# A change to a kernel

A Trainium2 kernel in Tile. Each change is traced through the code before it is run; then its result is given, and at the end why.

## The inputs

From the reference program:

~~~python
D_MODEL = 2048
BATCH = 1
SEQ = 256
DEPTH = 1
MOBA_HEADS = 8
MOBA_HEAD_DIM = 128
MOBA_WIDTH = MOBA_HEADS * MOBA_HEAD_DIM
MOBA_BLOCK = 256
MOBA_TOPK = 3
MOBA_Q_CHUNK = 64
PARTIAL_ROPE_DIM = MOBA_HEAD_DIM // 4
MLA_HEADS = 8
MLA_NOPE_DIM = 128
MLA_ROPE_DIM = 64
MLA_V_DIM = 128
MLA_Q_RANK = 512
MLA_KV_RANK = 256
MLA_WIDTH = MLA_HEADS * MLA_V_DIM
MLA_Q_BLOCK = 128
ROPE_THETA = 500000.0
D_FF = -(-8 * D_MODEL // (3 * 256)) * 256
EPS = 1e-6
N_BRANCHES = 2
IN_SIZES = (MOBA_WIDTH, MOBA_WIDTH, MOBA_WIDTH, MLA_Q_RANK, MLA_KV_RANK, MLA_ROPE_DIM, N_BRANCHES * D_MODEL)
IN_COLS = sum(IN_SIZES)
GLA_HEADS = 4
GLA_DK = 128
GLA_DV = 256
GLA_RANK = 16
GLA_TAU = 16.0
GLA_CHUNK = 64
DIFF_HEADS = 4
DIFF_DQK = 128
DIFF_DV = 2 * DIFF_DQK
Q_BLOCK = 128
D_FF_2 = 5632
CONV_W = 3
GLA_QK = GLA_HEADS * GLA_DK
GLA_V = GLA_HEADS * GLA_DV
DIFF_QK = DIFF_HEADS * 2 * DIFF_DQK
DIFF_V = DIFF_HEADS * DIFF_DV
MIX_WIDTH = GLA_V + DIFF_V
IN_COLS_2 = sum(IN_SPLITS)
def setup_inputs(seed=0):
    out = dict(first_inputs(seed))
    for name, value in second_inputs(seed + 1).items():
        if name != "x":
            out[name + "_2"] = value
    return out
def setup_inputs(seed=0):
    import zlib
    import numpy as np
    out = dict(_drawn_inputs(seed))
    spreads = {}
    factors = {'attn_norm': 5.311,
     'q_norm': 8.0,
     'kv_norm': 8.0,
     'b_alpha_2': 2.754,
     'lambda_q1_2': 8.0,
     'conv_b_2': 4.983,
     'ffn_norm': 8.0}
    for name, (base, spread) in spreads.items():
        noise = np.random.default_rng([zlib.crc32(name.encode()), seed]).standard_normal(out[name].shape)
        drawn = base * np.exp(spread * noise) if base else spread * noise
        out[name] = __import__('jax').numpy.asarray(drawn.astype(out[name].dtype))
    for name, factor in factors.items():
        out[name] = (out[name] * factor).astype(out[name].dtype)
    return out
~~~

## The kernel

This version passes the check below. Parts that the changes do not touch are left out, as marked.

~~~python
import math
from contextlib import ExitStack
import numpy as np
import concourse.bass as bass
import concourse.tile as tile
from concourse import mybir
F32 = mybir.dt.float32
F32R = mybir.dt.float32r
I32 = mybir.dt.int32
MASKT = mybir.dt.int8
AF = mybir.ActivationFunctionType
ALU = mybir.AluOpType
AX = mybir.AxisListType
P = 128
S = 256
D = 2048
KD = D // P
FF = 5632
KF = FF // P
EPS = 1e-6
NEG = -1.0e30
ROPE_THETA = 500000.0
# ... lines 23 to 33 stand in the diff
    return [kts[i:i + 8] for i in range(0, len(kts), 8)]
VA_COLS = ((0, 298), (298, 660), (660, 1024))
DV_COLS = ((0, 330), (330, 676), (676, 1024))
OPS = ("B11", "B22", "t1", "t3", "t2", "B21", "t4")
ROLES = {"B11": 0, "B22": 1, "t1": 2, "t3": 3, "t2": 4, "B21": 5, "t4": 6, "std": 7}
EARLY, LATE = (0, 2, 3, 4), (1, 5, 6, 7)
def group_order(npairs, rest, lead=0):
    rest, out = list(rest)[lead:], list(rest)[:lead]
    for c in range(0, npairs, 2):
# ... lines 43 to 49 stand in the diff
def weight_plan():
    plan, orders = [], {}
    def unit(key, *segs):
        plan.append((key, segs))
    def group(key, w, kts, ranges):
        for c, ch in enumerate(_chunks(kts)):
            unit(key + (c,), (w, ch, ranges))
    def agroup(key, w, ranges):
        for c in range(4):
            unit(key + (c,), (w, list(range(4 * c, 4 * c + 4)), ranges))
    def tgroup(key, w, kts, pairs, col, col2=None, lead=0):
        kts = list(kts)
        w1, w2 = (w, w) if isinstance(w, str) else w
        c1 = [(col, col + 512)]
        col2 = col2 or (col + 512 if isinstance(w, str) else col)
        c2 = [(col2, col2 + 512)]
        rest = [k for k in range(len(kts)) if not any(k in p for p in pairs)]
        for c in range(0, len(pairs), 2):
            pp = pairs[c:c + 2]
            ka, kb = [kts[a] for a, _ in pp], [kts[b] for _, b in pp]
            seg = lambda w, kk, c: [(w, [k], c) for k in kk]
            unit(key + ("pair", c, 0), *seg(w1, ka, c1), *seg(w2, kb, c2))
            unit(key + ("pair", c, 1), *seg(w2, ka, c2), *seg(w1, kb, c1))
        for i in range(0, len(rest), 2):
            unit(key + ("std", i), *[x for k in rest[i:i + 2] for x in ((w1, [kts[k]], c1), (w2, [kts[k]], c2))])
        orders[key] = group_order(len(pairs), rest, lead)
    for c in range(8):
        unit(("lat", c), ("w_in", [2 * c, 2 * c + 1], [(3072, 3840)]))
    def uq(u):
        segs = []
        for g in (2 * u, 2 * u + 1):
# ... lines 81 to 84 left out
            segs.append(("w_uq", [0, 1, 2, 3], rr))
# ... lines 86 to 92 left out
    uq(0)
    gate(0)
    uq(1)
    gate(1)
    unit(("kn",), *[("w_ukv", [0, 1], [(256 * h, 256 * h + 128) for h in (2 * g, 2 * g + 1)]) for g in range(4)])
    unit(("vb",), *[("w_ukv", [0, 1], [(256 * h + 128, 256 * h + 256) for h in range(4 * g, 4 * g + 4)])
                    for g in range(2)])
    for j in range(2, 16):
        if j < 10:
            h = j - 2
            perm = ((0, 16), (32, 48), (16, 32), (48, 128))
            group(("qk", h), "w_in", range(16), [(o + 128 * h + a, o + 128 * h + b) for o in (0, 1024) for a, b in perm])
        gate(j)
    for j in range(16):
        cr = [(128 * j, 128 * j + 128)]
        unit(("br", j), ("w_branch_a", list(range(8)), cr), ("w_branch_b", list(range(8)), cr))
    for g in range(2):
        tgroup(("out", g), "w_out", range(16), OUT_PAIRS, 1024 * g)
    for p, (i0, n) in enumerate(PARTS):
# ... lines 112 to 118 stand in the diff
        group(("gqk", h), "w_in_2", range(16), [(128 * h, 128 * h + 128), (512 + 128 * h, 640 + 128 * h)])
    for h in range(4):
        group(("dq", h), "w_in_2", range(16), [(3088 + 256 * h, 3344 + 256 * h)])
        group(("dk", h), "w_in_2", range(16), [(4112 + 256 * h, 4368 + 256 * h)])
    for g in range(2):
        agroup(("gv", g), "w_in_2", [(1024 + 512 * g, 1536 + 512 * g)])
    for g in range(4):
        group(("gg", g), "w_in_2", range(16), [(2048 + 256 * g, 2304 + 256 * g)])
    for g in range(2):
        tgroup(("wo", g), "w_o_2", list(range(8, 16)) + list(range(8)), WO_PAIRS, 1024 * g)
    for p, (i0, n) in enumerate(PARTS):
# ... lines 130 to 136 stand in the diff
PLAN, ORDERS = weight_plan()
UNIT_OF = {key: i for i, (key, _) in enumerate(PLAN)}
UNIT_COLS = [sum(len(kts) * _width(rr) for _, kts, rr in segs) for _, segs in PLAN]
def stream():
    out, u, seen = [], 0, set()
    while u < len(PLAN):
        key, n = PLAN[u][0], UNIT_COLS[u]
        of = key[:-2] if "std" in key else key[:-3] if "pair" in key else None
        if of in ORDERS:
            if of not in seen:
                seen.add(of)
                i = 0
                for x in ORDERS[of]:
                    if isinstance(x, int):
                        v = UNIT_OF[of + ("std", i // 2 * 2)]
                        out.append((v, 1024 * (i % 2), 1024 * (i % 2) + 1024))
                        i += 1
                    else:
                        v = UNIT_OF[of + ("pair", x[0], 0)]
                        out.append((x[1], v, UNIT_COLS[v] // 2))
        elif key[0] != "lat":
# ... lines 158 to 213 left out
class Acts:
    def __init__(self, items, n):
        self.items, self.n = items, n
    def __len__(self):
        return self.n
    def __getitem__(self, k):
        return self.items[k]
class Prog:
    PUMP_NS = 2400
    ACTIVE = 2
    def __init__(self, tc, t, dbg=None, stop=None):
        self.tc, self.nc, self.t = tc, tc.nc, t
        self.dbg, self.stop = dbg or {}, stop
        self.urgent, self.active, self.queue = [], [], []
# ... lines 228 to 231 left out
        self.live, self.trb = 0, None
        self.map = list(range(8))
        self.one = None
    def add(self, gen, urgent=False):
        t = Task(gen)
        (self.urgent if urgent else self.queue).append(t)
        return t
    def pump(self):
        while len(self.active) < self.ACTIVE and self.queue:
            self.active.append(self.queue.pop(0))
        for t in self.urgent + self.active:
            t.step()
        self.urgent = [t for t in self.urgent if not t.done]
        self.active = [t for t in self.active if not t.done]
    def finish(self, *tasks):
        while not all(t.done for t in tasks):
            self.pump()
    def finish_all(self):
        while self.urgent or self.active or self.queue:
# ... lines 251 to 273 left out
        return self.psp.tile([P, 512], F32, tag=f"bank{i}", name=tag, bufs=1)
    def tmp(self, tag="tmp", bufs=6):
        return self.ringa.tile([P, S], F32, tag=tag, name=tag, bufs=bufs)
    def load(self, *key):
        u = UNIT_OF[key]
        parts, n = [], 0
        while n < UNIT_COLS[u]:
# ... lines 281 to 283 left out
            parts.append((p[1], p[2], wh, wl))
# ... lines 285 to 311 left out
        return self.wp.tile([P, 1024], F32, tag="raw", name="raw", bufs=6)
    def fetch(self):
# ... lines 314 to 316 left out
        if self.live == 6 and p[0] not in ("t3", "t2", "t4"):
# ... lines 318 to 326 left out
        else:
            op, u, n = p
            parts = self.parts.setdefault(u, {})
            if op == "t1":
                parts["B12"] = get(u + 1, 0, n)
            elif op in ("B11", "B22"):
                parts[op] = get(u, 0 if op == "B11" else n, n if op == "B11" else 2 * n)
            elif op == "B21":
                parts[op] = get(u + 1, n, 2 * n)
            raw = None
        self.raws.append((p, raw))
        return True
    def divide(self):
        p, raw = self.raws.pop(0)
        if isinstance(p[0], int):
            n = p[2] - p[1]
        else:
            op, u, n = p
            parts = self.parts[u]
            to, a, b = {"B11": ("B11", 0, 0), "B22": ("B22", 0, 0), "B21": ("B21", 0, 0), "t1": ("B11", "B11", "B12"),
                        "t3": ("B12", "B12", "B22"), "t2": ("B11", "B11", "B22"), "t4": ("B11", "B11", "B21")}[op]
            raw = parts[to]
            if op == "t2":
# ... lines 350 to 352 left out
        wh, wl = self.high(raw, n)
        self.low_due()
        self.due = (wl, raw, wh, n, p[0])
        self.split.append((p, wh, wl))
    def low_due(self):
        if self.due:
            self.low(*self.due[:4])
            if self.due[4] not in ("B11", "t1", "t2", "B22"):
# ... lines 361 to 364 left out
        wp, bufs = (self.wx, self.wxn) if self.wx and self.nhalf % (4 + self.wxn) >= 4 else (self.wp, 4)
        wh = wp.tile([P, 1024], F32R, tag="wh", name="wh", bufs=bufs)
# ... lines 367 to 372 left out
        wh, wl = self.high(raw, n)
        self.low(wl, raw, wh, n)
        return wh, wl
    def load_unit(self, u, cuts=None, between=None):
# ... lines 377 to 379 left out
        for i, (a, b) in enumerate(zip([0] + cuts, cuts)):
            raw = self.raw(b - a)
            self.nc.sync.dma_start(raw[:, :b - a], self.t["w"][u][:, a:b])
            raws.append((a, b, raw))
# ... lines 384 to 386 left out
    def hl(self, src, scale=None):
        nc = self.nc
        o = self.hlp.tile([P, 2, S], F32R, tag="hl", name="hl", bufs=32)
        if scale is None:
            nc.scalar.activation(o[:, 0, :], src, AF.Copy)
            nc.vector.tensor_tensor(o[:, 1, :], src, o[:, 0, :].bitcast(F32), op=ALU.subtract)
        else:
            nc.scalar.activation(o[:, 0, :], src, AF.Copy, scale=scale)
            nc.vector.scalar_tensor_tensor(o[:, 1, :], src, scale, o[:, 0, :].bitcast(F32),
# ... lines 396 to 399 left out
        wh, wl = w
# ... lines 401 to 420 left out
        nc = self.nc
        accs = [self.bank("acc") for _ in range(2)]
        n = len(xs)
        for c in range(n // per):
            get = get_unit(c)
            for kk in range(per):
                k = c * per + kk
                wh, wl = get(kk * width, width)
                for t in range(2):
                    ts = slice(t * P, t * P + P)
                    xh, xl = xs[k][:, 0, ts], xs[k][:, 1, ts]
                    acc = accs[t][:, :width]
                    nc.tensor.matmul(acc, xh, wh, start=(k == 0), stop=False)
                    nc.tensor.matmul(acc, xh, wl, start=False, stop=False)
                    nc.tensor.matmul(acc, xl, wh, start=False, stop=(k == n - 1))
                    self.tick(655 * width // 512)
        return accs
    def joined(self, a, acc):
        if a is None:
# ... lines 440 to 446 stand in the diff
        b1, b2 = xb[:, 0:P], xb[:, P:]
        nc.vector.tensor_tensor(f[:, 0, :], a2, b2, op=ALU.subtract)
# ... lines 449 to 455 stand in the diff
    def group_t(self, key, xs, cs, pairs, early, late, tasks=()):
        nc = self.nc
        b = {}
        place = lambda r: self.psp.tile([P, 512], F32, tag=f"bank{self.map[ROLES[r]]}", name="q", bufs=1)
        self.one = self.map[ROLES["t2"]]
        left = dict.fromkeys(OPS, 3 * len(pairs))
        std = (("B21", "B22"), ("t4", "std"))
        left["std"] = 0
        for r in std[0] + std[1]:
            left[r] += 3 * (len(xs) - 2 * len(pairs))
        total = dict(left)
        def product(r, x, w):
            if r not in b:
                b[r] = place(r)
            for i, j in ((0, 0), (0, 1), (1, 0)):
                nc.tensor.matmul(b[r], x[i], w[j], start=left[r] == total[r], stop=left[r] == 1)
                left[r] -= 1
                self.tick(229)
        t0, t1 = slice(0, P), slice(P, S)
        cut = lambda x, ts: (x[:, 0, ts], x[:, 1, ts])
        for step in ORDERS[key]:
            p, wh, wl = self.take()
            self.fill()
            if isinstance(step, int):
                assert PLAN[p[0]][0][:len(key)] == key, (key, p)
                for t, ts in enumerate((t0, t1)):
                    for m in (1, 0):
                        product(std[t][m], cut(xs[step], ts), [h[:, 512 * m:512 * m + 512] for h in (wh, wl)])
                continue
            c, op = step
            assert p[0] == op and PLAN[p[1]][0] == key + ("pair", c, 0), (key, p)
            if op == "t2":
                self.finish(*tasks)
            for i, (ka, kb) in enumerate(pairs[c:c + 2]):
                w = [h[:, 512 * i:512 * i + 512] for h in (wh, wl)]
                cmb = lambda m: (cs[c + i][:, 0, m, :], cs[c + i][:, 1, m, :])
                x = {"B11": lambda: cut(xs[ka], t0), "B21": lambda: cut(xs[kb], t0), "B22": lambda: cmb(2),
                     "t4": lambda: cut(xs[kb], t1), "t1": lambda: cmb(0), "t2": lambda: cmb(1),
                     "t3": lambda: cmb(3)}[op]()
                product(op, x, w)
            if op == "t4" and not left["t2"]:
                early(b)
                self.one = self.map[ROLES["t3"]]
        late(b)
        self.map = [self.map[i] for i in EARLY + LATE]
        self.one = self.map[ROLES["t2"]]
    def sums(self, b, to=None):
        nc = self.nc
        e, w, v, c = to or [self.fz.tile([P, 512], F32, tag="ft", name="ft", bufs=4) for _ in range(4)]
        nc.scalar.activation(e, b["B11"], AF.Copy)
        nc.vector.tensor_tensor(v, b["t2"], e, op=ALU.subtract)
        nc.vector.tensor_tensor(w, b["t1"], v, op=ALU.add)
        nc.vector.scalar_tensor_tensor(c, b["t3"], -1.0, w, op0=ALU.mult, op1=ALU.add)
        nc.vector.tensor_tensor(v, b["t3"], v, op=ALU.subtract)
        return [e, w, v, c]
    LATE_OF = ("B21", "B22", "t4", "std")
    LATE_IN = (1, 0, 3, 2)
    def blocks(self, h, g):
        return [h[t][:, 1024 * g + 512 * m:1024 * g + 512 * m + 512] for t in range(2) for m in range(2)]
    def residual(self, h, g, new=False):
        nc = self.nc
        at = self.blocks(h, g)
        def early(b):
            if new:
                self.sums(b, at)
                return
            for a, x in zip(at, self.sums(b)):
                nc.vector.tensor_tensor(a, a, x, op=ALU.add)
        def late(b):
            for i in self.LATE_IN:
                nc.vector.tensor_tensor(at[i], b[self.LATE_OF[i]], at[i], op=ALU.add)
        return early, late
    def squares(self, src, ss):
        sq = self.fz.tile([P, 512], F32, tag="sq", name="sq", bufs=1)
        self.nc.scalar.activation(sq, src, AF.Square, accum_out=ss)
    def mean_of(self, ss):
        m = self.small()
# ... lines 533 to 539 stand in the diff
        for _ in range(wait):
            yield
        for i in range(0, n, 2):
            b = self.bank("tr")
            for j in range(2):
                for t in range(2):
                    o = 256 * j + 128 * t
                    self.nc.tensor.transpose(b[:, o:o + P], src[t][:, (i + j) * P:(i + j + 1) * P], self.cst("ident"))
            for j in range(2):
                done(i + j, b[:, 256 * j:256 * j + 256])
            yield
    def sum_halves(self, acc, out=None):
        nc = self.nc
        e = self.tmp("ev", 3)
        nc.scalar.activation(e, acc[:, S:], AF.Copy)
        if out is None:
            out = self.tmp()
        nc.vector.tensor_tensor(out, acc[:, :S], e, op=ALU.add)
        return out
    def evac(self, acc, out, rB, scale=None):
        t = self.sum_halves(acc)
        if scale is None:
            self.nc.vector.tensor_tensor(out, t, rB, op=ALU.mult)
        else:
            self.nc.vector.scalar_tensor_tensor(out, t, scale, rB, op0=ALU.mult, op1=ALU.mult)
# ... lines 565 to 569 left out
    def square(self, src, scale=1.0):
        sq = self.tmp("sq", 2)
        self.nc.scalar.activation(sq, src, AF.Square, scale=scale)
        return sq
    def stat_add(self, acc, src, scale=1.0):
        if acc is None:
            acc = self.tmp("ssq", 2)
            self.nc.scalar.activation(acc, src, AF.Square, scale=scale)
            return acc
        sq = self.square(src, scale)
# ... lines 580 to 610 left out
    def norm(self, res, acc, n, wait=0):
        for _ in range(wait):
            yield
        res.r = self.rsqrt(self.mean_eps(self.stat_sum([acc])[:, 0:2], n))
        yield
        yield
        res.B = self.bcast(res.r)
    def scores(self, pairs, scale, slope=1.0):
# ... lines 619 to 626 left out
        nc.vector.scalar_tensor_tensor(s, b[:, :384], scale, self.amask, op0=ALU.mult, op1=ALU.add)
        nm, l, rl = self.small(), self.small(), self.small()
        tiles = ((0, 128), (128, 384))
# ... lines 630 to 633 left out
        for t, (a, e) in enumerate(tiles):
            nc.scalar.activation(s[:, a:e], s[:, a:e], AF.Exp, scale=slope, bias=nm[:, t:t + 1],
# ... lines 636 to 650 left out
    def softmax_head(self, pairs, scale, v, out):
        nc = self.nc
        p, rl = self.scores(pairs(), scale)
# ... lines 654 to 662 left out
        out.append(self.hl(b[:, :S]))
# ... lines 664 to 666 left out
    def rope_tables(self):
# ... lines 668 to 672 left out
        sn, cs = self.p1.tile([P, 2, S], F32, name="sn"), self.p1.tile([P, 2, S], F32, name="cs")
# ... lines 674 to 696 left out
        nc.scalar.activation(cs, kk, AF.Sin)
        for i in range(2):
            nc.vector.tensor_scalar(sn[:, i, :], sn[:, i, :], self.cst("sgn", i, i + 1), None, op0=ALU.mult)
        self.sn, self.cs = sn, cs
    def rope_mla(self, x, out):
# ... lines 702 to 707 left out
        nc.vector.tensor_tensor(out, x, self.cs[:, 0, :], op=ALU.mult)
        nc.vector.tensor_tensor(out, out, sw, op=ALU.add)
    def rope_moba(self, qk):
# ... lines 711 to 716 left out
        nc.vector.tensor_tensor(qk[0:64], qk[0:64], bc(self.cs), op=ALU.mult)
        nc.vector.tensor_tensor(qk[0:64], qk[0:64], sw, op=ALU.add)
    def block1_mix(self):
# ... lines 720 to 722 left out
        def load_x(c):
            raw = self.hlp.tile([P, 2, S], F32R, tag="hl", name="x", bufs=32).bitcast(F32)
            nc.sync.dma_start(raw, self.t["xT"][:, 2 * c * S:2 * (c + 1) * S].rearrange("p (k t) -> p k t", k=2))
            for k in range(2):
                xs.append(raw[:, k, :])
# ... lines 728 to 731 left out
        for c in range(8):
# ... lines 733 to 740 left out
            for k in kts:
                xh.append(self.hl(xs[k], self.col("attn_norm", k)))
            for k in (kts if c < 6 else range(12, KD) if c == 6 else ()):
                ss = self.stat_add(ss, xs[k])
            if c == 6:
                tx = self.add(self.norm(nx, ss, D), urgent=True)
# ... lines 747 to 752 left out
        def latents(accs, gain):
            hs, st = [], None
            for i, acc in enumerate(accs):
                c = self.evac(acc, self.tmp(), nx.B)
                hs.append(self.hl(c, self.col(gain, i)))
# ... lines 758 to 761 left out
        tq = self.add(self.norm(nq, st, 512, 5), urgent=True)
        ckv, st = latents(accs[4:], "kv_norm")
        tkv = self.add(self.norm(nkv, st, 256, 6), urgent=True)
        vb, va = [[], []], [[t1k("v") for _ in range(4)] for _ in range(2)]
        kr = t1k("kr")
        def va_group(g):
# ... lines 768 to 771 left out
            if g == 0:
                kt = t1k("krt").rearrange("p (t c) -> p t c", t=2)
                for t in range(2):
                    nc.scalar.activation(kt[:, t, :].rearrange("p (i c) -> p i c", i=2),
                                         accs[t][:, 0:64].unsqueeze(1).broadcast_to([P, 2, 64]),
                                         AF.Copy, scale=nx.r[:, t:t + 1])
                self.add(rope_key(kt), urgent=True)
            while a < b:
                e = min(b, (a // S + 1) * S)
                for t in range(2):
                    nc.scalar.activation(va[t][a // S][:, a % S:a % S + e - a], accs[t][:, o:o + e - a], AF.Copy,
                                         scale=nx.r[:, t:t + 1])
# ... lines 784 to 795 left out
        def v_out(dst, accs, r):
            for i in range(2):
                for t in range(2):
                    v = t1k("v")
                    nc.scalar.activation(v, accs[t][:, i * S:(i + 1) * S], AF.Copy, scale=r[:, t:t + 1])
                    dst[t].append(v)
        qn, qr, kn = [], [], []
        def uq(u):
            get = self.load("uq", u)
            for gg in range(2):
# ... lines 806 to 809 left out
                for m in range(2):
                    if u < 2:
                        qn.append(self.evac(accs[m], t1k("qn"), nq.B))
                    else:
                        q0, q1 = t1k("qr0"), t1k("qr")
                        self.evac(accs[m], q0, nq.B)
                        ropes.append(self.add(self.rope_mla(q0, q1)))
                        qr.append(q1)
        def ukv():
            get = self.load("kn")
            for g in range(4):
# ... lines 821 to 824 left out
                for m in range(2):
                    kn.append(self.evac(accs[m], t1k("kn"), nkv.B))
# ... lines 827 to 835 left out
        def gate_group(j):
            accs = self.group_w(("gate", j), xh)
            gates.append([self.evac(accs[m], t1k("gate"), nx.B) for m in range(2)])
        yb, ya, gates = [], [], []
# ... lines 840 to 867 left out
        for j in range(2, 16):
            if j < 10:
                qk_group(j - 2)
            gate_group(j)
        self.finish_all()
        mixed, cm = [], []
        for j in range(16):
            get = self.load("br", j)
            za, zb = gates[j]
            for z in (za, zb):
                nc.scalar.activation(z, z, AF.Sigmoid)
            accs = [self.bank("acc") for _ in range(2)]
            for m, ys in enumerate((ya, yb)):
                for k in range(8):
                    self.mm_w(accs[m], get(1024 * m + 128 * k, 128), ys[k], k == 0, k == 7)
            for m, z in enumerate((za, zb)):
                t = self.sum_halves(accs[m])
                nc.vector.tensor_tensor(z, t, z, op=ALU.mult)
            nc.vector.tensor_tensor(za, za, zb, op=ALU.add)
# ... lines 887 to 893 stand in the diff
        h = [self.hp.tile([P, D], F32, name=f"h{t}") for t in range(2)]
        for t in range(2):
            nc.scalar.dma_start(h[t], self.t["xtok"][:, t * D:(t + 1) * D])
        hn, cs, xg = [], [], {}
        ss = self.ring.tile([P, 2, 4], F32, name="ss", tag="ss", bufs=4)
        def done(j, src):
            hn.append(self.hl(src, self.col("ffn_norm", j)))
            for i, p in enumerate(GU_PAIRS):
                if j in p:
                    x = self.tmp("xg", 3)
                    nc.scalar.activation(x, src, AF.Copy, scale=self.col("ffn_norm", j))
                    xg[j] = x
                    if all(k in xg for k in p):
                        cs.append(self.combos(xg[p[0]], xg[p[1]], self.fz))
        task = None
        for g in range(2):
            early, late = self.residual(h, g)
            self.group_t(("out", g), mixed, cm, OUT_PAIRS, early, late, [task] if task else ())
            for i, a in enumerate(self.blocks(h, g)):
                self.squares(a, ss[:, i // 2, 2 * g + i % 2:2 * g + i % 2 + 1])
            src = [h[t][:, 1024 * g:1024 * g + 1024] for t in range(2)]
            task = self.add(self.turned(src, 8, (lambda g: lambda i, x: done(8 * g + i, x))(g), 2), urgent=True)
        nh = Norm()
        nh.r = self.rsqrt(self.mean_of(ss))
        return h, Acts(hn, KD), cs, nh, task
    def block1_ffn(self, h, hn, cs, nh, th):
        nc = self.nc
# ... lines 921 to 955 stand in the diff
            for g in range(2):
                if last and g:
# ... lines 958 to 964 stand in the diff
                    for i, a in enumerate(self.blocks(h, g)):
                        at = slice(2 * g + i % 2, 2 * g + i % 2 + 1)
                        self.squares(a, sa[:, i // 2, at])
                        nc.vector.tensor_tensor(a, a, gain[:, 512 * (i % 2):512 * (i % 2) + 512], op=ALU.mult)
                        self.squares(a, sb[:, i // 2, at])
                    def done(i, s, g=g):
                        x2.append(self.hl(s, self.col("attn_pre_norm_2", 8 * g + i)))
                    t0 = self.add(self.turned(src, 8, done, 2), urgent=True)
        self.look, self.ahead = 2, False
        self.fill()
        self.one, self.trb = None, (self.nbank + 7) % 8
        n1, n12 = Norm(), Norm()
        n1.r = self.rsqrt(self.mean_of(sa))
        r1sq, ms, m2 = self.small(), self.small(), self.small()
        nc.vector.tensor_tensor(r1sq, n1.r, n1.r, op=ALU.mult)
        nc.vector.reduce_sum(m2, sb, axis=AX.X)
        nc.vector.scalar_tensor_tensor(ms, m2, 1.0 / D, r1sq, op0=ALU.mult, op1=ALU.mult)
        nc.vector.tensor_scalar(ms, ms, EPS, None, op0=ALU.add)
        n12.r = self.small()
        nc.vector.tensor_tensor(n12.r, n1.r, self.rsqrt(ms), op=ALU.mult)
        def factors():
            while not t0.done:
                yield
            n12.B = self.bcast(n12.r)
        return Acts(x2, KD), n1, n12, t0, self.add(factors(), urgent=True)
# ... lines 990 to 1003 left out
    def block2_mix(self, x, nr, tx, tr):
# ... lines 1005 to 1028 left out
        def decay(ga, bT):
# ... lines 1030 to 1042 left out
            for tt in range(2):
                z = self.bank("ms")
                zs.append(z)
# ... lines 1046 to 1049 left out
            nc.scalar.activation(e, e, AF.Exp, scale=-1.0)
# ... lines 1051 to 1060 left out
        def v_group(key, dst, g):
            accs = self.group_a(lambda c: self.load(key, g, c), x, 4)
            self.finish(tr)
            for t in range(2):
                nc.scalar.activation(dst[t][:, 512 * g:512 * g + 512], accs[t], AF.Copy, scale=nr.r[:, t:t + 1])
# ... lines 1066 to 1068 left out
        for g, (a, b) in enumerate(DV_COLS):
# ... lines 1070 to 1073 left out
            for t in range(2):
                if g == 0:
                    nc.scalar.activation(ga[:, t, :], accs[t][:, 0:16], AF.Copy, scale=nr.r[:, t:t + 1])
                nc.scalar.activation(dv[t][:, a:b], accs[t][:, o:n], AF.Copy, scale=nr.r[:, t:t + 1])
# ... lines 1078 to 1098 left out
        def gla_level(n):
# ... lines 1100 to 1131 left out
            nc.scalar.activation(lo, lo, AF.Exp, scale=-1.0)
# ... lines 1133 to 1139 left out
        yd, yg, cw = [], [], []
        def diff(h, q, k):
            yield
            slope = 2.0 ** (-8.0 * (h + 1) / 4)
            p1, rl1 = self.scores(((q[:, 0, :], k[:, 0, :]),), 128.0 ** -0.5 / slope, slope)
            yield
            p2, rl2 = self.scores(((q[:, 1, :], k[:, 1, :]),), 128.0 ** -0.5 / slope, slope)
            ml = self.small()
            nc.vector.tensor_scalar(ml, rl2, lam, None, op0=ALU.mult)
            for t, (a, e) in enumerate(((0, 128), (128, 384))):
                nc.vector.tensor_scalar(p2[:, a:e], p2[:, a:e], ml[:, t:t + 1], None, op0=ALU.mult)
                nc.vector.scalar_tensor_tensor(p1[:, a:e], p1[:, a:e], rl1[:, t:t + 1], p2[:, a:e],
                                               op0=ALU.mult, op1=ALU.subtract)
            yield
            yield
            yield
            pT = self.transp(p1)
            yield
            b = self.bank("ms")
            for d in range(2):
                o = 256 * h + 128 * d
                self.pv(b[:, d * S:(d + 1) * S], dv[0][:, o:o + P], dv[1][:, o:o + P], pT[:, :S], pT[:, S:])
# ... lines 1162 to 1168 stand in the diff
            accs = self.group_w((("dq", "dk")[i % 2], i // 2), x)
            t = pair("dqk")
            for m in range(2):
                self.evac(accs[m], t[:, m, :], nr.B)
            self.add(gla_level(i))
            if i % 2:
                self.add(diff(i // 2, q, t))
            q = t
        gv = [m4("gv") for _ in range(2)]
        v_group("gv", gv, 0)
        v_group("gv", gv, 1)
        gg = self.colt[:, COL_OFF["gla_norm_2"]:COL_OFF["gla_norm_2"] + 2]
        def gla_out(g, go):
            b = self.bank("ms")
            for d in range(2):
                o = 256 * g + 128 * d
                self.pv(b[:, d * S:(d + 1) * S], gv[0][:, o:o + P], gv[1][:, o:o + P], AC[:, g, :], A1[:, g, :])
            yield from self.head_norm(b, gg, go)
        gos = [pair("go") for _ in range(4)]
        tasks = [self.add(gla_out(g, gos[g])) for g in range(4)]
        for g in range(4):
            accs = self.group_w(("gg", g), x)
            zs = []
            for m in range(2):
                z = self.tmp("aux", 5)
                self.evac(accs[m], z, nr.B)
                nc.scalar.activation(z, z, AF.Silu)
                zs.append(z)
            self.finish(tasks[g])
            for m in range(2):
                nc.vector.tensor_tensor(zs[m], gos[g][:, m, :], zs[m], op=ALU.mult)
                yg.append(self.hl(zs[m]))
        self.finish_all()
        return yd + yg, cw
    def block2_out(self, ys, cw, h, n1):
# ... lines 1204 to 1206 left out
        for t in range(2):
            nc.scalar.activation(h[t], h[t], AF.Copy, scale=n1.r[:, t:t + 1])
        self.look, self.ahead = 3, True
        for g in range(2):
            gain = self.row(1, g)
            early, late = self.residual(m, g, new=True)
            self.group_t(("wo", g), ys, cw, WO_PAIRS, early, late)
            at = self.blocks(m, g)
            for i in self.LATE_IN:
                self.squares(at[i], ss[:, i // 2, 2 * g + i % 2:2 * g + i % 2 + 1])
            if g:
                r = self.rsqrt(self.mean_of(ss))
                self.keep_warm(14)
            for i in range(4):
                nc.vector.tensor_tensor(at[i], at[i], gain[:, 512 * (i % 2):512 * (i % 2) + 512], op=ALU.mult)
        xn, cs, xg = [], [], {}
        def done(j, src):
            xn.append(self.hl(src, self.col("ffn_pre_norm_2", j)))
            for p in FI_PAIRS:
                if j in p:
# ... lines 1227 to 1233 stand in the diff
                for t in range(2):
                    nc.vector.scalar_tensor_tensor(h[t][:, at], m[t][:, at], r[:, t:t + 1], h[t][:, at],
                                                   op0=ALU.mult, op1=ALU.add)
                for t in range(2):
                    self.squares(h[t][:, at], sx[:, t, c:c + 1])
                yield from self.turned([h[t][:, at] for t in range(2)], 4, lambda i, x: done(4 * c + i, x), 0)
            nx.r = self.rsqrt(self.mean_of(sx))
        nx = Norm()
        task = self.add(operand(), urgent=True)
        while len(xn) < 2:
            task.step()
        return Acts(xn, KD), cs, nx, task
    def block2_ffn(self, h, xn, cs, nx, tx):
        nc = self.nc
        f = self.m
        self.look = 4
        ss = self.ring.tile([P, 2, 4], F32, name="ss", tag="ss", bufs=4)
        def gated(g, res, acts, ca):
            for i in (0, 2, 1, 3):
                nc.scalar.activation(res[i], res[i], AF.Copy, scale=nx.r[:, i // 2:i // 2 + 1])
            yield
            yield
            ys = {}
            for i in range(4):
                b = self.bank("tr")
                for m in range(2):
                    for t in range(2):
                        o = 256 * m + 128 * t
                        nc.tensor.transpose(b[:, o:o + P], res[2 * t + m][:, P * i:P * i + P], self.cst("ident"))
                au = self.tail.tile([P, 512], F32, tag="au", name="au", bufs=2)
                nc.scalar.activation(au, b, AF.Copy)
                a, u = au[:, :S], au[:, S:]
                j = 4 * g + i
                y = self.tail.tile([P, S], F32, tag="y", name="y", bufs=4)
                nc.scalar.activation(y, a, AF.Identity, scale=self.col("conv_w_2", 88 + j), bias=self.col("conv_b_2", j))
                nc.vector.scalar_tensor_tensor(y[:, 1:], a[:, :S - 1], self.col("conv_w_2", 44 + j), y[:, 1:],
                                               op0=ALU.mult, op1=ALU.add)
                nc.vector.scalar_tensor_tensor(y[:, 2:], a[:, :S - 2], self.col("conv_w_2", j), y[:, 2:],
                                               op0=ALU.mult, op1=ALU.add)
                nc.scalar.activation(y, y, AF.Gelu_apprx_tanh)
                nc.vector.tensor_tensor(y, u, y, op=ALU.mult)
# ... lines 1275 to 1283 stand in the diff
            acts, ca = [], []
            for g in range(i0 // 4, (i0 + n) // 4):
                res = []
                def late(b):
                    for i in (0, 2, 1, 3):
                        nc.vector.tensor_tensor(res[i], b[self.LATE_OF[i]], res[i], op=ALU.add)
                self.group_t(("fi", g), xn, cs, FI_PAIRS, lambda b: res.extend(self.sums(b)), late, [task])
                task = self.add(gated(g, res, acts, ca), urgent=True)
                task.step()
            last = p == len(PARTS) - 1
# ... lines 1294 to 1300 stand in the diff
                        self.squares(at[i], ss[:, i // 2, 2 * g + i % 2:2 * g + i % 2 + 1])
                    if g:
                        r = self.rsqrt(self.mean_of(ss))
                    for i in range(4):
                        nc.vector.tensor_tensor(at[i], at[i], gain[:, 512 * (i % 2):512 * (i % 2) + 512], op=ALU.mult)
        for c in range(4):
            for t in range(2):
                at = slice(512 * c, 512 * c + 512)
                nc.vector.scalar_tensor_tensor(f[t][:, at], f[t][:, at], r[:, t:t + 1], h[t][:, at],
                                               op0=ALU.mult, op1=ALU.add)
                nc.sync.dma_start(self.t["out"][:, t * D + 512 * c:t * D + 512 * c + 512], f[t][:, at])
    def build(self):
        nc, tc, t = self.nc, self.tc, self.t
        with ExitStack() as ctx:
            pool = lambda name, **kw: ctx.enter_context(tc.tile_pool(name=name, bufs=1, **kw))
            cp = pool("cp")
            self.wp = pool("wp")
            self.hlp = pool("hlp")
            self.ring = pool("ring")
# ... lines 1320 to 1329 left out
            self.cb = pool("cb")
            with ExitStack() as c0:
                self.ringa = c0.enter_context(tc.tile_pool(name="ringa", bufs=1))
                with ExitStack() as c1:
                    self.p1 = c1.enter_context(tc.tile_pool(name="p1", bufs=1))
                    self.att = c1.enter_context(tc.tile_pool(name="att1", bufs=1))
                    self.load_mask(0)
                    mixed, cm = self.block1_mix()
                self.hp = ctx.enter_context(tc.tile_pool(name="hp", bufs=1, side="right"))
                with ExitStack() as c2:
                    self.fz = c2.enter_context(tc.tile_pool(name="fz", bufs=1))
                    self.wx, self.wxn = c2.enter_context(tc.tile_pool(name="wx1", bufs=1)), 1
                    h, hn, cs, nh, th = self.block1_out(mixed, cm)
                    x2, n1, n12, tx, tn = self.block1_ffn(h, hn, cs, nh, th)
                with ExitStack() as c3:
# ... lines 1345 to 1347 left out
                    ys, cw = self.block2_mix(x2, n12, tx, tn)
            self.fz = ctx.enter_context(tc.tile_pool(name="fz2", bufs=1))
            self.tail = ctx.enter_context(tc.tile_pool(name="tail", bufs=1))
            self.m = [self.tail.tile([P, D], F32, name=f"m{t}") for t in range(2)]
            self.wx, self.wxn = ctx.enter_context(tc.tile_pool(name="wx", bufs=1)), 1
            xn, cs, nx, tx = self.block2_out(ys, cw, h, n1)
            self.block2_ffn(h, xn, cs, nx, tx)
# ... lines 1355 to 1376 left out
    x = ins["x"].reshape(S, KD, P)
    walpha = np.zeros((64, 512), np.float32)
    walpha[0:16] = ins["w_alpha_up_2"].reshape(16, 512)
    walpha[32] = ins["b_alpha_2"].reshape(512)
    cst, att, masks = constants()
    cols = np.concatenate([ins[n].reshape(c, P).T for n, c in COLS] + [cst], axis=1)
    return {
        "w": w,
        "xT": np.ascontiguousarray(x.transpose(2, 1, 0)).reshape(P, KD * S),
        "pos": ins["positions"].reshape(1, S),
        "cols": np.ascontiguousarray(cols),
        "xtok": np.ascontiguousarray(ins["x"].reshape(2, P, D).transpose(1, 0, 2)).reshape(P, 2 * D),
        "rows": np.stack([ins[n].reshape(D) for n in ("final_norm", "attn_post_norm_2", "ffn_post_norm_2")]),
        "walpha": walpha,
        "att": att,
        "masks": masks,
    }
def unpack(o):
    return np.ascontiguousarray(o.reshape(P, 2, D).transpose(1, 0, 2)).reshape(1, S, D)
# ... lines 1396 to 1402 stand in the diff
        t[name] = nc.dram_tensor(f"in_{name}_dram", a.shape, mybir.dt.from_np(a.dtype), kind="ExternalInput").ap()
    t["out"] = nc.dram_tensor("out_0_dram", (P, KD * S), F32, kind="ExternalOutput").ap()
    with tile.TileContext(nc) as tc:
        Prog(tc, t).build()
    r = _run(nc, [arrays], core_ids=[0])
    return unpack(r.results[0]["out_0_dram"])
~~~

## The check

Each version is built for the chip and then run in the instruction-level simulator with its race detector on. The run must end, and the outputs must be finite and agree with the reference within bounds. A version can fail by a data race, a semaphore race, a deadlock, NaN or inf, wrong values, a read of memory that it has not written, or a refusal by the build. The simulator fills memory that was never written with NaN and refuses most reads of bytes that still belong to an earlier tile. Tile gives a tile its slot at its first write; tiles of one tag take their slots in the order in which the code first writes them, while other ready work may be reordered; a deadlock over slots is found when the kernel is built.

## Change 1, to the kernel above

~~~diff
--- before.py
+++ after.py
@@ -23,11 +23,11 @@
 LAMBDA_INIT = 0.8 - 0.6 * math.exp(-0.3 * 0)
 PARTS = ((0, 16), (16, 16), (32, 12))
 OUT_PAIRS = ((0, 1), (2, 3))
-GU_PAIRS = ((0, 4), (1, 5))
-DOWN_PAIRS = ((0, 1), (2, 3))
+GU_PAIRS = ((0, 4), (1, 5), (2, 6))
+DOWN_PAIRS = ((0, 1), (2, 3), (4, 5))
 WO_PAIRS = ((0, 1), (2, 3))
 FI_PAIRS = ((4, 5), (6, 7))
-FO_PAIRS = ((0, 1), (2, 3))
+FO_PAIRS = ((0, 1), (2, 3), (4, 5))
 UCOLS = 2048
 def _chunks(kts):
     kts = list(kts)
@@ -43,7 +43,7 @@
         for op in OPS:
             if op == "t2" and c == 0:
                 out += [rest.pop(0) for _ in range(3)]
-            elif op in ("t1", "t3", "t2") and c or op == "B21":
+            elif op in ("t1", "t2") and c or op == "B21":
                 out.append(rest.pop(0))
             out.append((c, op))
     return out + rest
@@ -112,7 +112,7 @@
         for g in range(i0 // 4, (i0 + n) // 4):
             tgroup(("gu", g), ("w_gate", "w_up"), range(16), GU_PAIRS, 512 * g)
         for g in range(2):
-            tgroup(("down", p, g), "w_down", range(i0, i0 + n), DOWN_PAIRS, 1024 * g)
+            tgroup(("down", p, g), "w_down", range(i0, i0 + n), DOWN_PAIRS[:n // 5], 1024 * g)
     for g, (a, b) in enumerate(DV_COLS):
         agroup(("dv", g), "w_in_2", ([] if g else [(3072, 3088)]) + [(5136 + a, 5136 + b)])
     for h in range(4):
@@ -130,7 +130,7 @@
         for g in range(i0 // 4, (i0 + n) // 4):
             tgroup(("fi", g), "w_ffn_in_2", range(16), FI_PAIRS, 512 * g, FF + 512 * g, 0 if g else 4)
         for g in range(2):
-            tgroup(("fo", p, g), "w_ffn_out_2", range(i0, i0 + n), FO_PAIRS, 1024 * g)
+            tgroup(("fo", p, g), "w_ffn_out_2", range(i0, i0 + n), FO_PAIRS[:n // 5], 1024 * g)
     return plan, orders
 def _width(ranges):
     return sum((b if a is None else b - a) for a, b in ranges)
@@ -440,7 +440,7 @@
             return acc
         self.nc.vector.tensor_tensor(a, acc, a, op=ALU.add)
         return a
-    def combos(self, xa, xb, pool):
+    def combos(self, xa, xb, pool, bufs=3, tag="combo"):
         nc = self.nc
         f = self.ring.tile([P, 4, P], F32, tag="cmb", name="cmb", bufs=1)
         a1, a2 = xa[:, 0:P], xa[:, P:]
@@ -449,7 +449,7 @@
         nc.vector.tensor_tensor(f[:, 3, :], a1, a2, op=ALU.subtract)
         nc.vector.tensor_tensor(f[:, 1, :], a1, f[:, 0, :], op=ALU.subtract)
         nc.vector.tensor_tensor(f[:, 2, :], b1, f[:, 1, :], op=ALU.subtract)
-        o = pool.tile([P, 2, 4, P], F32R, tag="combo", name="combo", bufs=2)
+        o = pool.tile([P, 2, 4, P], F32R, tag=tag, name="combo", bufs=bufs)
         nc.scalar.activation(o[:, 0], f, AF.Copy)
         nc.vector.tensor_tensor(o[:, 1], f, o[:, 0].bitcast(F32), op=ALU.subtract)
         return o
@@ -533,7 +533,7 @@
         self.nc.vector.reduce_sum(m, ss, axis=AX.X)
         return self.mean_eps(m, D)
     def row(self, i, g):
-        o = self.fz.tile([P, 1024], F32, tag="row", name="row", bufs=2)
+        o = self.fz.tile([P, 1024], F32, tag="row", name="row", bufs=1)
         self.nc.scalar.dma_start(o, self.t["rows"][i:i + 1, 1024 * g:1024 * g + 1024].broadcast_to([P, 1024]))
         return o
     def turned(self, src, n, done, wait):
@@ -887,7 +887,7 @@
             mixed.append(self.hl(za))
             for a, b in OUT_PAIRS:
                 if j == b:
-                    cm.append(self.combos(gates[a][0], za, self.cb))
+                    cm.append(self.combos(gates[a][0], za, self.cb, 2))
         return mixed, cm
     def block1_out(self, mixed, cm):
         nc = self.nc
@@ -921,35 +921,33 @@
         x2 = []
         sa, sb = [self.ring.tile([P, 2, 4], F32, name="ss", tag="ss", bufs=4) for _ in range(2)]
         self.look, self.ahead = 4, True
-        def gated(res, acts, ca):
+        def gated(res, acts, ca, xg):
             z = []
             for t in range(2):
                 g, u = res[2 * t:2 * t + 2]
                 r = nh.r[:, t:t + 1]
-                zt = self.fz.tile([P, 512], F32, tag="z", name="z", bufs=2)
-                nc.scalar.activation(zt, g, AF.Silu, scale=r)
-                nc.vector.scalar_tensor_tensor(zt, u, r, zt, op0=ALU.mult, op1=ALU.mult)
-                z.append(zt)
-            xg = {}
+                nc.scalar.activation(g, g, AF.Silu, scale=r)
+                nc.vector.scalar_tensor_tensor(u, u, r, g, op0=ALU.mult, op1=ALU.mult)
+                z.append(u)
             def done(i, src):
                 j = len(acts)
                 acts.append(self.hl(src))
-                for p in DOWN_PAIRS:
+                for p in DOWN_PAIRS[:n // 5]:
                     if j in p:
                         xg[j] = self.tmp("xg", 3)
                         nc.scalar.activation(xg[j], src, AF.Copy)
                         if all(k in xg for k in p):
-                            ca.append(self.combos(xg[p[0]], xg[p[1]], self.cb))
+                            ca.append(self.combos(xg[p[0]], xg[p[1]], self.fz, tag="act"))
             yield from self.turned(z, 4, done, 3)
         for p, (i0, n) in enumerate(PARTS):
-            acts, ca, task = [], [], th
+            acts, ca, xg, task = [], [], {}, th
             for g in range(i0 // 4, (i0 + n) // 4):
                 sb_ = []
                 def late(b):
                     for i in self.LATE_IN:
                         nc.vector.tensor_tensor(sb_[i], b[self.LATE_OF[i]], sb_[i], op=ALU.add)
                 self.group_t(("gu", g), hn, cs, GU_PAIRS, lambda b: sb_.extend(self.sums(b)), late, [task] if task else ())
-                task = self.add(gated(sb_, acts, ca), urgent=True)
+                task = self.add(gated(sb_, acts, ca, xg), urgent=True)
                 task.step()
             last = p == len(PARTS) - 1
             t0 = task
@@ -958,7 +956,7 @@
                     self.wx, self.look = None, 3
                 early, late = self.residual(h, g)
                 operands = Acts(acts, n)
-                self.group_t(("down", p, g), operands, ca, DOWN_PAIRS, early, late, [t0])
+                self.group_t(("down", p, g), operands, ca, DOWN_PAIRS[:n // 5], early, late, [t0])
                 if last:
                     src = [h[t][:, 1024 * g:1024 * g + 1024] for t in range(2)]
                     gain = self.row(0, g)
@@ -1162,7 +1160,7 @@
             o = pair("do")
             yield from self.head_norm(b, dgain, o)
             if len(cw) < len(WO_PAIRS):
-                cw.append(self.combos(o[:, 0, :], o[:, 1, :], self.cb))
+                cw.append(self.combos(o[:, 0, :], o[:, 1, :], self.cb, 2))
             for d in range(2):
                 yd.append(self.hl(o[:, d, :]))
         for i in range(8):
@@ -1227,7 +1225,7 @@
                     xg[j] = self.tail.tile([P, S], F32, tag="xg", name="xg", bufs=3)
                     nc.scalar.activation(xg[j], src, AF.Copy, scale=self.col("ffn_pre_norm_2", j))
                     if all(k in xg for k in p):
-                        cs.append(self.combos(xg[p[0]], xg[p[1]], self.fz))
+                        cs.append(self.combos(xg[p[0]], xg[p[1]], self.fz, 2))
         def operand():
             for c in range(4):
                 at = slice(512 * c, 512 * c + 512)
@@ -1275,9 +1273,9 @@
                 ys[len(acts)] = y
                 k = len(acts)
                 acts.append(self.hl(y))
-                for p in FO_PAIRS:
+                for p in FO_PAIRS[:n // 5]:
                     if k == p[1]:
-                        ca.append(self.combos(ys[p[0]], y, self.cb))
+                        ca.append(self.combos(ys[p[0]], y, self.tail))
                 yield
         task = tx
         for p, (i0, n) in enumerate(PARTS):
@@ -1294,7 +1292,7 @@
             for g in range(2):
                 gain = self.row(2, g) if last else None
                 early, late = self.residual(f, g, new=p == 0)
-                self.group_t(("fo", p, g), Acts(acts, n), ca, FO_PAIRS, early, late, [task])
+                self.group_t(("fo", p, g), Acts(acts, n), ca, FO_PAIRS[:n // 5], early, late, [task])
                 if last:
                     at = self.blocks(f, g)
                     for i in self.LATE_IN:
@@ -1396,7 +1394,7 @@
 def kernel(**inputs):
     import concourse.bacc as _bacc
     from concourse.bass_utils import run_bass_kernel_spmd as _run
-    nc = _bacc.Bacc("TRN2", target_bir_lowering=False, num_devices=1, dynamic_dma_scratch_size=2048)
+    nc = _bacc.Bacc("TRN2", target_bir_lowering=False, num_devices=1, dynamic_dma_scratch_size=1024)
     arrays, t = {}, {}
     for name, a in pack(inputs).items():
         arrays[f"in_{name}_dram"] = a
~~~

### Trace

1. The diff, hunk by hunk.
 - Constants: `GU_PAIRS`, `DOWN_PAIRS` and `FO_PAIRS` grow from two pairs to three. `OUT_PAIRS`, `WO_PAIRS` and `FI_PAIRS` stay at two.
 - `group_order`: "t3" no longer pops a rest step when c is nonzero.
 - `weight_plan`: "down" and "fo" use `[:n // 5]`.
 - `combos`: gains `bufs=3` and `tag`; the tile is 2*4*128*4 = 4096 bytes per partition.
 - `row`: bufs 2 becomes 1, at 4096 bytes each.
 - `block1_mix`: keeps 2 buffers in `cb`.
 - `block1_ffn`: tag "z" goes, and SiLU and the product run in place on the "ft" tiles. `xg` becomes shared per part, and the combos move to `fz` tag "act".
 - The "down" call: takes sliced pairs.
 - `diff` and block 2's `done`: pass 2 explicitly.
 - `block2_ffn`: sliced pairs, combos in `tail`.
 - Bacc: DMA scratch 2048 becomes 1024.

2. Does the plan agree with the consumption order for three pairs?
 - With 16 k-tiles, `rest` has 10 entries. For c=0, three pop before t2 and one before B21. For c=2, t1, t2 and B21 pop one each. That is 7 popped and 3 appended, so all 10 appear in ascending order.
 - The std units hold `rest[i:i + 2]` and `stream` counts ints in the same order, so they match.
 - For c=2, `pp` has one pair. The unit is two 512-column segments, 1024 columns, and `UNIT_COLS[v] // 2` = 512. `group_t` takes `pairs[2:4]`, one entry, and slices `h[:, 0:512]`. Consistent.
 - The short part has n=12, and 12 // 5 = 2 pairs, with 8 rest steps of which 4 are popped. For n=16, 16 // 5 = 3. Plan and call use the same slices.

3. Do the PSUM counts close? `left` starts at 9 for t1, t2, t3 and B11. B21, B22 and t4 start at 9 + 3*10 = 39, and "std" at 30. Pair steps give 3 per pair and rest steps give 3 to each of the four std roles. Every start falls on the first matmul and every stop on the last. `early` needs `left["t2"]` at 0, which first holds at t4 of c=2, after t1, t3 and B11 of c=2. Closed by that order.

4. Is `cs[2]` filled in Python before use in "gu"? `done` for j=0..7 belongs to the task of out group 0, finished at t2 of out group 1 through `[task]`. With `GU_PAIRS`, `cs` gains an entry at j=4, 5 and 6, so three entries exist before the first gu group. The list is complete; its on-chip tiles still need slots.

5. Slots of "combo" in `fz`: three combos, `bufs=3`, all live through the gu groups. Three slots suffice. In `fz` "act", a 16-tile part makes three and the next part's wait for the previous down groups, whose operations come earlier. No circle.

6. What of the inputs to those combos? In `block1_out`, an unchanged line reads `x = self.tmp("xg", 3)`. `tmp` allocates `self.ringa.tile([P, S], F32, tag=tag, name=tag, bufs=bufs)`, so the tag "xg" has three slots. The condition `if j in p` now also matches j=2 and j=6.
 - `turned` calls `done(i + j, ...)` in ascending order, so the first writes come in the order x0, x1, x2, x4, x5, x6.
 - x0 takes slot 0, x1 slot 1, x2 slot 2. At j=3 nothing is allocated.
 - At j=4, the fourth tile x4 is first written by `nc.scalar.activation(x, src, AF.Copy, ...)`. It needs a slot that one of x0, x1, x2 has released.

7. Can any of the three be released before x4 is written?
 - x0's reader is `self.combos(xg[0], xg[4], self.fz)`, called only after x4's activation. Inside, `f[:, 0, :]` is a2 minus b2, with b2 from x4. Then `f[:, 1, :]` is a1 (from x0) minus `f[:, 0, :]`. That read of x0 depends on x4's contents.
 - x1 is read by the combo with x5, and x2 by the combo with x6. Both x5 and x6 come after x4 in the tag's order.
 - So x4 waits for x0, x1 or x2, each of which waits on x4 or a later tile of the tag. Reordering other ready work cannot help, since tiles of a tag are first written in code order.

8. Did the earlier version avoid this? With pairs (0,4) and (1,5) the order was x0, x1, x4, x5. x4 took the third slot, combo(0,4) ran and freed x0, and x5 took it. The peak demand was three; now it is four against the same three slots. No hunk touches that `tmp("xg", 3)` line.

9. The other "xg" user, in `gated` of `block1_ffn`, has adjacent pairs (0,1), (2,3), (4,5). The order x0, x1, x2, x3 frees x0 and x1 before x3 needs a slot, so it is safe. Block 2's "y" has 4 buffers and adjacent pairs, also safe.

10. The in-place SiLU writes `res[2t]` and then `res[2t+1]`, SBUF fp32 on ScalarE and VectorE, both legal. The transposes read `u` afterwards. The next `early` writes "ft" after `finish(*tasks)`, so the readers of the four slots come earlier in code. The single "row" buffer is refilled for g=1 only after g=0's multiplies were emitted. Closed.

11. Space in the block 1 phase: `fz` gains 4096 for "combo" and 12288 for "act", and loses 4096 for "row" and 4096 for "z". That is +8192, less the scratch cut. Block 2 gains 12288 in `tail` and loses 4096. The totals depend on left-out pool contents and cannot be formed.

12. Weighing: step 7 is a certain cycle on every schedule, over the slots of tag "xg" in `ringa`, found when the build schedules slots. A space refusal is only possible. Forecast: the build should stop with a slot deadlock around x4's first write in `block1_out`.

Verdict before the run: it deadlocks (chance of passing: 3 in 100).

### Result

The version deadlocked.

~~~text
DeadlockException: Deadlock detected!
Tile row_12441 (needed by I-12442, InstDMACopy from kernel.py::537) is waiting for a slot of tag 'row' (without tag= or offset=, a tile's tag is its name) of pool 'fz' (bufs=1); all of that tag's slots are held by row_12128.
Tile tr_6018 (needed by I-6019, InstMatmult from kernel.py::547) is waiting for a slot of tag 'bank1' of pool 'psp' (bufs=1); all of that tag's slots are held by tr_5974.
Tile xg_5982 (needed by I-5983, InstActivation from kernel.py::904) is waiting for a slot of tag 'xg' (without tag= or offset=, a tile's tag is its name) of pool 'ringa' (bufs=3); all of that tag's slots are held by xg_5918, xg_5923, xg_5952.
Tile wh_6315 (needed by I-6317, InstActivation from kernel.py::368) is waiting for a slot of tag 'wh' (without tag= or offset=, a tile's tag is its name) of pool 'wx1' (bufs=1); all of that tag's slots are held by wh_6267.
Tile tr_6342 (needed by I-6343, InstMatmult from kernel.py::547) is waiting for a slot of tag 'bank2' of pool 'psp' (bufs=1); all of that tag's slots are held by q_5864.
Tile wh_6288 (needed by I-6290, InstActivation from kernel.py::368) is waiting for a slot of tag 'wh' (without tag= or offset=, a tile's tag is its name) of pool 'wp' (bufs=4); all of that tag's slots are held by wh_5934, wh_6228, wh_6271, wh_6275.
Tile q_6339 (needed by I-6340, InstMatmult from kernel.py::471) is waiting for a slot of tag 'bank7' of pool 'psp' (bufs=1); all of that tag's slots are held by q_5908.
Tile q_6354 (needed by I-6355, InstMatmult from kernel.py::471) is waiting for a slot of tag 'bank6' of pool 'psp' (bufs=1); all of that tag's slots are held by q_5927.
Tile raw_6326 (needed by I-6327, InstDMACopy from kernel.py::323) is waiting for a slot of tag 'raw' (without tag= or offset=, a tile's tag is its name) of pool 'wp' (bufs=6); all of that tag's slots are held by raw_6138, raw_6226, raw_6264, raw_6286, raw_6299, raw_6312.
[cut]
~~~

## Trying a fix

Step 7 found it: at line 904 xg_5982 is x4, and xg_5918, xg_5923, xg_5952 are x0, x1, x2, which fill `ringa`'s three slots. The third pair of `GU_PAIRS` sets it off. A third pair opened only after x5 costs no space, unlike a fourth slot.

~~~diff
--- before.py
+++ after.py
@@ -24,5 +24,5 @@
 PARTS = ((0, 16), (16, 16), (32, 12))
 OUT_PAIRS = ((0, 1), (2, 3))
-GU_PAIRS = ((0, 4), (1, 5), (2, 6))
+GU_PAIRS = ((0, 4), (1, 5), (6, 7))
 DOWN_PAIRS = ((0, 1), (2, 3), (4, 5))
 WO_PAIRS = ((0, 1), (2, 3))
~~~

The order becomes x0, x1, x4, x5, x6, x7. The combo of x0 and x4 frees two slots, that of x1 and x5 frees the rest, and x6 with x7 fits: the peak is three. `cs` keeps its order, and ten rest tiles remain, with tile 8 still third. The main risk is what the deadlock may have hidden. It should pass. Chance of passing: 77 in 100.

The patched version passed the check.

The pass confirms that the new pairing removes the circle, and no space refusal showed; the patched version was not run on a chip. The patch cures the fault, with no size changed. Three pairs remain, but the third is now 6 and 7, so its combination waits for x7 instead of x6. Another place to mend is the slot count of "xg", untested here, at 1024 bytes more per partition.

## Why change 1 failed

A tile keeps its slot until its last access, read or write, has finished, and the tiles of one tag are first written in code order. A tile whose only reader also needs a later tile of the same tag therefore has to find that later tile a free slot. The order of first writes comes from the check's statement, and which tiles hold the slots from the message. Before the change, two pairs let the first partner arrive as the third tile, within the three slots.

On a chip. The build stops while the instructions are being ordered, so no program exists and nothing reaches a chip.

The trace in hindsight. The forecast was right. Steps 6 and 7 decided it, and step 8's count of peak demand holds. Step 11 left the space total open because pool contents are left out; the patched version changes no size, so its pass settles that doubt for this build. Its pass is also consistent with the three-pair plan, the PSUM counts, the in-place SiLU and the single "row" buffer of steps 2, 3 and 10, since those lines stand in it, though no run tested any of them alone.

To carry over. When a list of pairs that drives tile creation grows or is re-spaced, list the tiles of the tag in the order of their first writes and count how many are live when each partner arrives, the partner included; compare the largest count with `bufs` on the unchanged allocation line.
